# A fifth S5 parameter slot in its own SBUF tensor, and a reordered GpSimd parameter-preparation loop

A Trainium2 kernel in raw Bass, reviewed for correctness before it was run.

## The reference

~~~python
import math
import jax, jax.numpy as jnp
from jax import lax
import numpy as np
D_MODEL = 2048
BATCH = 1
SEQ = 256
DEPTH = 2
CHUNK = 64
EPS = 1e-6
D_MIX = D_MODEL
D_LRU = D_MIX // 2
LRU_BLOCKS = 16
LRU_BLOCK = D_LRU // LRU_BLOCKS
CONV_WIDTH = 4
LRU_C = 8.0
HEAD_DIM = 64
N_Q_HEADS = (D_MIX - D_LRU) // HEAD_DIM
N_KV_HEADS = 2
Q_PER_KV = N_Q_HEADS // N_KV_HEADS
Q_DIM = N_Q_HEADS * HEAD_DIM
KV_DIM = N_KV_HEADS * HEAD_DIM
IN_COLS = 2 * D_LRU + Q_DIM + 2 * KV_DIM
WINDOW = 128
WINDOW_CHUNKS = WINDOW // CHUNK
S5_GROUP = 16
S5_GROUPS = D_MODEL // S5_GROUP
S5_STATE = 64
D_FF = 4 * D_MODEL
N_EVEN = (DEPTH + 1) // 2
N_ODD = DEPTH // 2
NEG_INF = -1e30
kernel_name = "hybrid_rglru_swa_sink_s5_trunk"
def rmsnorm(x, g):
    xf = x.astype(jnp.float32)
    y = xf * lax.rsqrt(jnp.mean(xf * xf, axis=-1, keepdims=True) + EPS) * g.astype(jnp.float32)
    return y.astype(x.dtype)
def _linear_combine(c1, c2):
    a1, b1 = c1
    a2, b2 = c2
    return a1 * a2, a2 * b1 + b2
def causal_depthwise_conv(x, w, b):
    L = x.shape[1]
    xp = jnp.pad(x, ((0, 0), (CONV_WIDTH - 1, 0), (0, 0)))
    y = b + xp[:, 0:L] * w[0]
    for k in range(1, CONV_WIDTH):
        y = y + xp[:, k:k + L] * w[k]
    return y
def rg_lru(x, w_a, b_a, w_x, b_x, lam):
    B_, L, _ = x.shape
    xf = x.astype(jnp.float32)
    xb = xf.reshape(B_, L, LRU_BLOCKS, LRU_BLOCK)
    r = jax.nn.sigmoid(jnp.einsum('blhi,hij->blhj', xb, w_a.astype(jnp.float32)).reshape(B_, L, D_LRU)
                       + b_a.astype(jnp.float32))
    i = jax.nn.sigmoid(jnp.einsum('blhi,hij->blhj', xb, w_x.astype(jnp.float32)).reshape(B_, L, D_LRU)
                       + b_x.astype(jnp.float32))
    log_a = -LRU_C * r * jax.nn.softplus(-lam.astype(jnp.float32))
    a = jnp.exp(log_a)
    u = jnp.sqrt(-jnp.expm1(2.0 * log_a)) * (i * xf)
    _, h = lax.associative_scan(_linear_combine, (a, u), axis=1)
    return h
def swa_sink_attention(q, k, v, q_gain, k_gain, sinks):
    B_, L = q.shape[:2]
    n_chunks = L // CHUNK
    q = rmsnorm(q.astype(jnp.float32), q_gain)
    k = rmsnorm(k.astype(jnp.float32), k_gain)
    v = v.astype(jnp.float32)
    qc = q.reshape(B_, n_chunks, CHUNK, N_KV_HEADS, Q_PER_KV, HEAD_DIM)
    def band(t):
        t = t.reshape(B_, n_chunks, CHUNK, N_KV_HEADS, HEAD_DIM)
        tp = jnp.pad(t, ((0, 0), (WINDOW_CHUNKS - 1, 0), (0, 0), (0, 0), (0, 0)))
        return jnp.concatenate([tp[:, s:s + n_chunks] for s in range(WINDOW_CHUNKS)], axis=2)
    kb, vb = band(k), band(v)
    chunk_idx = jnp.arange(n_chunks)[:, None]
    key_slot = jnp.arange(WINDOW_CHUNKS * CHUNK)[None, :] // CHUNK
    valid = chunk_idx >= (WINDOW_CHUNKS - 1 - key_slot)
    scores = jnp.einsum('bnqkgd,bnjkd->bnkgqj', qc, kb) * (HEAD_DIM ** -0.5)
    scores = jnp.where(valid[None, :, None, None, None, :], scores, NEG_INF)
    sink = sinks.astype(jnp.float32).reshape(N_KV_HEADS, Q_PER_KV)[None, None, :, :, None, None]
    m = jnp.maximum(jnp.max(scores, axis=-1, keepdims=True), sink)
    p = jnp.exp(scores - m)
    denom = jnp.sum(p, axis=-1, keepdims=True) + jnp.exp(sink - m)
    o = jnp.einsum('bnkgqj,bnjkd->bnqkgd', p / denom, vb)
    return o.reshape(B_, L, Q_DIM)
def s5_grouped(u, lam_re, lam_im, log_step, b_re, b_im, c_re, c_im, d_skip):
    B_, L, _ = u.shape
    uf = u.astype(jnp.float32).reshape(B_, L, S5_GROUPS, S5_GROUP)
    lam = lax.complex(lam_re.astype(jnp.float32), lam_im.astype(jnp.float32))
    step = jnp.exp(log_step.astype(jnp.float32))[:, None]
    lam_bar = jnp.exp(lam * step)
    b = lax.complex(b_re.astype(jnp.float32), b_im.astype(jnp.float32))
    b_bar = ((lam_bar - 1.0) / lam)[:, :, None] * b
    bu = jnp.einsum('blgh,gph->blgp', uf.astype(jnp.complex64), b_bar)
    a = jnp.broadcast_to(lam_bar, bu.shape)
    _, h = lax.associative_scan(_linear_combine, (a, bu), axis=1)
    c = lax.complex(c_re.astype(jnp.float32), c_im.astype(jnp.float32))
    y = jnp.real(jnp.einsum('blgp,ghp->blgh', h, c)) \
        + d_skip.astype(jnp.float32).reshape(S5_GROUPS, S5_GROUP) * uf
    return y.reshape(B_, L, D_MODEL)
def setup_inputs(seed: int = 0) -> dict:
    key = jax.random.key(seed)
    ks = jax.random.split(key, 32)
    f32 = jnp.float32
    nrm = lambda k, shape, s: jax.random.normal(k, shape, f32) * s
    x = jax.random.normal(ks[0], (BATCH, SEQ, D_MODEL), f32)
    mix_norm_e = 1.0 + nrm(ks[1], (N_EVEN, D_MODEL), 0.02)
    w_in_e = nrm(ks[2], (N_EVEN, D_MODEL, IN_COLS), D_MODEL ** -0.5)
    conv_w = nrm(ks[3], (N_EVEN, CONV_WIDTH, D_LRU), CONV_WIDTH ** -0.5)
    conv_b = nrm(ks[4], (N_EVEN, D_LRU), 0.01)
    lru_wa = nrm(ks[5], (N_EVEN, LRU_BLOCKS, LRU_BLOCK, LRU_BLOCK), LRU_BLOCK ** -0.5)
    lru_ba = nrm(ks[6], (N_EVEN, D_LRU), 0.01)
    lru_wx = nrm(ks[7], (N_EVEN, LRU_BLOCKS, LRU_BLOCK, LRU_BLOCK), LRU_BLOCK ** -0.5)
    lru_bx = nrm(ks[8], (N_EVEN, D_LRU), 0.01)
    a_pow = jax.random.uniform(ks[9], (N_EVEN, D_LRU), f32, 0.9, 0.999)
    s = a_pow ** (1.0 / LRU_C)
    lru_lambda = jnp.log(s) - jnp.log1p(-s)
    q_gain = 1.0 + nrm(ks[10], (N_EVEN, HEAD_DIM), 0.02)
    k_gain = 1.0 + nrm(ks[11], (N_EVEN, HEAD_DIM), 0.02)
    sinks = nrm(ks[12], (N_EVEN, N_Q_HEADS), 0.5)
    w_out_e = nrm(ks[13], (N_EVEN, D_MIX, D_MODEL), D_MIX ** -0.5)
    mix_norm_o = 1.0 + nrm(ks[14], (N_ODD, D_MODEL), 0.02)
    n_idx = jnp.broadcast_to(jnp.arange(S5_STATE, dtype=f32), (N_ODD, S5_GROUPS, S5_STATE))
    s5_lam_re = -0.5 + nrm(ks[15], (N_ODD, S5_GROUPS, S5_STATE), 0.01)
    s5_lam_im = jnp.pi * n_idx + nrm(ks[16], (N_ODD, S5_GROUPS, S5_STATE), 0.01)
    s5_log_step = jax.random.uniform(ks[17], (N_ODD, S5_GROUPS), f32, math.log(1e-3), math.log(1e-1))
    s5_b_re = nrm(ks[18], (N_ODD, S5_GROUPS, S5_STATE, S5_GROUP), (2 * S5_GROUP) ** -0.5)
    s5_b_im = nrm(ks[19], (N_ODD, S5_GROUPS, S5_STATE, S5_GROUP), (2 * S5_GROUP) ** -0.5)
    s5_c_re = nrm(ks[20], (N_ODD, S5_GROUPS, S5_GROUP, S5_STATE), 0.5)
    s5_c_im = nrm(ks[21], (N_ODD, S5_GROUPS, S5_GROUP, S5_STATE), 0.5)
    s5_d = nrm(ks[22], (N_ODD, D_MODEL), 1.0)
    w_glu = nrm(ks[23], (N_ODD, D_MODEL, 2 * D_MODEL), D_MODEL ** -0.5)
    ffn_norm = 1.0 + nrm(ks[24], (DEPTH, D_MODEL), 0.02)
    w_up = nrm(ks[25], (DEPTH, D_MODEL, D_FF), D_MODEL ** -0.5)
    w_down = nrm(ks[26], (DEPTH, D_FF, D_MODEL), D_FF ** -0.5)
    return {"x": x, "mix_norm_e": mix_norm_e, "w_in_e": w_in_e, "conv_w": conv_w, "conv_b": conv_b,
            "lru_wa": lru_wa, "lru_ba": lru_ba, "lru_wx": lru_wx, "lru_bx": lru_bx,
            "lru_lambda": lru_lambda, "q_gain": q_gain, "k_gain": k_gain, "sinks": sinks,
            "w_out_e": w_out_e, "mix_norm_o": mix_norm_o, "s5_lam_re": s5_lam_re,
            "s5_lam_im": s5_lam_im, "s5_log_step": s5_log_step, "s5_b_re": s5_b_re,
            "s5_b_im": s5_b_im, "s5_c_re": s5_c_re, "s5_c_im": s5_c_im, "s5_d": s5_d,
            "w_glu": w_glu, "ffn_norm": ffn_norm, "w_up": w_up, "w_down": w_down}
def reference(x, mix_norm_e, w_in_e, conv_w, conv_b, lru_wa, lru_ba, lru_wx, lru_bx, lru_lambda,
              q_gain, k_gain, sinks, w_out_e, mix_norm_o, s5_lam_re, s5_lam_im, s5_log_step,
              s5_b_re, s5_b_im, s5_c_re, s5_c_im, s5_d, w_glu, ffn_norm, w_up, w_down):
    B_, L, _ = x.shape
    split_at = [D_LRU, 2 * D_LRU, 2 * D_LRU + Q_DIM, 2 * D_LRU + Q_DIM + KV_DIM]
    for layer in range(DEPTH):
        j = layer // 2
        if layer % 2 == 0:
            h = rmsnorm(x, mix_norm_e[j])
            proj = h @ w_in_e[j]
            x_br, gate_br, q, k, v = jnp.split(proj, split_at, axis=-1)
            x_br = causal_depthwise_conv(x_br, conv_w[j], conv_b[j])
            y_lru = rg_lru(x_br, lru_wa[j], lru_ba[j], lru_wx[j], lru_bx[j], lru_lambda[j]) \
                * jax.nn.gelu(gate_br.astype(jnp.float32))
            y_att = swa_sink_attention(q.reshape(B_, L, N_Q_HEADS, HEAD_DIM),
                                       k.reshape(B_, L, N_KV_HEADS, HEAD_DIM),
                                       v.reshape(B_, L, N_KV_HEADS, HEAD_DIM),
                                       q_gain[j], k_gain[j], sinks[j])
            mixed = jnp.concatenate([y_lru, y_att], axis=-1).astype(x.dtype)
            x = x + mixed @ w_out_e[j]
        else:
            h = rmsnorm(x, mix_norm_o[j])
            y = s5_grouped(h, s5_lam_re[j], s5_lam_im[j], s5_log_step[j], s5_b_re[j], s5_b_im[j],
                           s5_c_re[j], s5_c_im[j], s5_d[j])
            g = jax.nn.gelu(y).astype(x.dtype) @ w_glu[j]
            val, gate = jnp.split(g, 2, axis=-1)
            x = x + val * jax.nn.sigmoid(gate)
        h = rmsnorm(x, ffn_norm[layer])
        x = x + jnp.square(jax.nn.relu(h @ w_up[layer])) @ w_down[layer]
    return x
_drawn_inputs = setup_inputs
def setup_inputs(seed=0):
    import zlib
    import numpy as np
    out = dict(_drawn_inputs(seed))
    spreads = {}
    factors = {'mix_norm_e': 6.058,
     'conv_b': 8.342,
     'lru_ba': 48.781,
     'lru_bx': 46.082,
     'q_gain': 8.0,
     'k_gain': 8.0,
     'sinks': 8.0,
     'mix_norm_o': 184.435,
     's5_lam_re': 200.0,
     'ffn_norm': 8.0}
    for name, (base, spread) in spreads.items():
        noise = np.random.default_rng([zlib.crc32(name.encode()), seed]).standard_normal(out[name].shape)
        drawn = base * np.exp(spread * noise) if base else spread * noise
        out[name] = __import__('jax').numpy.asarray(drawn.astype(out[name].dtype))
    for name, factor in factors.items():
        out[name] = (out[name] * factor).astype(out[name].dtype)
    return out
~~~

## The kernel before

This version passed the check below.

Parts that the change does not touch are left out, as marked.

~~~python
from contextlib import ExitStack, contextmanager
import math
import concourse.bass as bass
from concourse import mybir
F32 = mybir.dt.float32
F32R = mybir.dt.float32r
ACT = mybir.ActivationFunctionType
ALU = mybir.AluOpType
AX = mybir.AxisListType
P = 128
D = 2048
L = 256
KC = D // P
EPS = 1e-6
DL = D // 2
LC = DL // P
NKV = 2
NH = 2 * LC + NKV
HD = 64
CH = 64
NCH = L // CH
QKV0 = 2 * DL
LRU_C = 8.0
FF = 4 * D
QTR = FF // D
UK = 4
NU = KC // UK
TW = 2 * P
NT = 64
TPC = 4
SH = 16
CT = 4
NC4 = L // CT
NSLOT = 4
S_IN, S_OUT, S_DIR, S_COS, S_SIN, S_ALL = 0, 512, 1024, 1280, 1536, 2048
TWO_PI_INV = 1.0 / (2.0 * math.pi)
MAGIC = 1.5 * 2.0 ** 23
PI_HI = 6.28125
PI_MID = 0.0019350051879882812
PI_LO = 2.0 * math.pi - PI_HI - PI_MID
PI_CLAMP = 3.1415925
P_Q = 0
P_KV = P_Q + 4
P_XB = P_KV + 1
P_GT = P_XB + 4
P_OUT = P_GT + 4
P_MLP0 = P_OUT + 8
P_GLU = P_MLP0 + 16 * QTR
P_MLP1 = P_GLU + 16
SLOT_SUM, SLOT_ROOT, SLOT_INV, SLOT_WIDE, SLOT_Q = 1, 2, 3, 4, 5
ATT0 = 6
GATE0 = ATT0 + 2 * LC
G_MIX0, G_MIX1, G_FF0, G_FF1, C_D, C_CW, C_CB = 0, 16, 32, 48, 64, 80, 112
N_PCOL = 120
C_BA, C_BX, C_LAM, C_QG, C_KG = 0, 8, 16, 24, 25
N_PCOL2 = 26
N_PAR = 20
class Tally:
# ... lines 59 to 61 left out
    def value(self):
        return self.start + self.count
    def skip(self, n):
        self.count += n
# ... lines 66 to 80 left out
            t.start, t.count = at + i * k, 0
        yield i
        for (t, k), was in zip(per_trip, seen):
            assert t.seen - was == k, (t.sem, t.seen - was, k)
    for (t, k), at, was in zip(per_trip, entry, seen):
        t.start, t.count, t.seen = at + n * k, 0, was + n * k
def trunk_kernel(nc, x, mix_norm_e, w_in_e, conv_w, conv_b, lru_wa, lru_ba, lru_wx, lru_bx, lru_lambda,
                 q_gain, k_gain, sinks, w_out_e, mix_norm_o, s5_lam_re, s5_lam_im, s5_log_step,
                 s5_b_re, s5_b_im, s5_c_re, s5_c_im, s5_d, w_glu, ffn_norm, w_up, w_down, out):
    w_in, w_out, w_gl = w_in_e[0], w_out_e[0], w_glu[0]
    ctx = ExitStack()
    with ctx:
        def sb(name, shape, dt=F32, on=ctx):
            return on.enter_context(nc.sbuf_tensor(name, shape, dt))
        def sem(name):
            return ctx.enter_context(nc.semaphore(name))
        par_d = nc.dram_tensor("s5_params", (KC, P, S_ALL), F32, kind="Internal").ap()
        u_d = nc.dram_tensor("s5_u", (KC, P, L), F32, kind="Internal").ap()
        y_d = nc.dram_tensor("s5_y_d", (KC, P, L), F32, kind="Internal").ap()
        xT = sb("xT", [P, KC, L])
        with ExitStack() as o:
            slot = sb("slot", [P, NSLOT, S_ALL], on=o)
        A1 = sb("A1", [P, KC, 2 * L], F32R)
        with ExitStack() as o:
            xc = sb("xc", [P, LC, L], on=o)
            lr = sb("lr", [P, LC, L], on=o)
            s5w = sb("s5w", [P, 20, NT], on=o)
            prow = sb("prow", [N_PCOL, P], on=o)
            prow2 = sb("prow2", [N_PCOL2, P], on=o)
            lrow = sb("lrow", [P, P], on=o)
            srow = sb("srow", [1, 2 * NT + 2 * LC], on=o)
        A2 = sb("A2", [P, KC, 2 * L], F32R)
        raw = sb("raw", [P, NU, UK, TW])
        Wh = sb("Wh", [P, NU, UK, TW], F32R)
        Wl = sb("Wl", [P, NU, UK, TW], F32R)
        with ExitStack() as o:
            xin = sb("xin", [P, 2, D], on=o)
        with ExitStack() as o:
            bc = sb("bc", [P, 2, 2, KC * HD], on=o)
            lamp = sb("lamp", [P, 2, NT, CT], on=o)
            ep = sb("ep", [P, 2, NT, CT], on=o)
            t4 = sb("t4", [P, 4, TPC, SH, CT], on=o)
            bp = sb("bp", [P, 2, 2, TPC, SH, CT], on=o)
            ct = sb("ct", [P, 2, 2, TPC, SH], on=o)
            stg = sb("stg", [P, 2, S_ALL], on=o)
            kx = sb("kx", [P, KC, TPC * SH], on=o)
            kd1 = sb("kd1", [P, 2, TPC, SH], on=o)
        with ExitStack() as o:
            us = sb("us", [P, KC, TPC, NC4], on=o)
            us2 = sb("us2", [P, 4, TPC, NC4], on=o)
            ab = sb("ab", [P, 2, 2, TPC, 2, NC4], on=o)
            zb = sb("zb", [P, 2, TPC, 2, NC4], on=o)
            pp = sb("pp", [P, 2, 2, TPC, 2, NC4 + 1], on=o)
            yb = sb("yb", [P, 2, TPC, NC4], on=o)
            yt = sb("yt", [P, 3, L], on=o)
            uc = sb("uc", [P, 2, 2, CT, NC4], on=o)
            rss = sb("rss", [P, NC4], on=o)
        with ExitStack() as o:
            lt = sb("lt", [P, LC, L], on=o)
        qT = sb("qT", [P, LC, L])
        kvT = sb("kvT", [P, 2, L])
        with ExitStack() as o:
            li = sb("li", [P, LC, L], on=o)
        xb = sb("xb", [P, LC, L + 3])
        gT = sb("gT", [P, LC, L])
        wax = sb("wax", [P, 2, LC, P])
        with ExitStack() as o:
            la = sb("la", [P, LC, L], on=o)
        pb = sb("pb", [P, 2, NCH, P])
        pt = sb("pt", [P, 2, NCH, P])
        kd = sb("kd", [P, NKV, L])
        vw = sb("vw", [P, 3, P])
        rsel = sb("rsel", [NH, NH, HD])
        cross = sb("cross", [P, 2, 2, L])
        sq = sb("sq", [P, 2, L])
        ss = sb("ss", [P, 2, L])
        rs = sb("rs", [P, L])
        nv = sb("nv", [P, L])
        nw = sb("nw", [P, L])
        xsq = sb("xsq", [P, 2])
        ident = sb("ident", [P, P])
        ones = sb("ones", [P, P])
        hsel = sb("hsel", [P, 34])
        pcol = sb("pcol", [P, N_PCOL])
        pcol2 = sb("pcol2", [P, N_PCOL2])
        lcol = sb("lcol", [P, 2, NT])
        scol = sb("scol", [P, NT + LC])
        rot1 = sb("rot1", [P, 2, NT])
        rot4 = sb("rot4", [P, 2, NT])
        rho = sb("rho", [P, NT])
        rho4 = sb("rho4", [P, NT])
        lam = sb("lam", [P, 2, NT])
        coef = sb("coef", [P, 2, NT])
        dcol = sb("dcol", [P, NT])
        idm = sb("idm", [P, SH])
        jm = sb("jm", [P, CT])
        ls = sb("ls", [P, 6, LC])
        am = sb("am", [P, 2, 6, NCH])
        ps = ctx.enter_context(nc.psum_tensor("ps", [P, 4, 512], F32))
        px = ctx.enter_context(nc.psum_tensor("px", [P, 4, 512], F32))
        x_loaded = [sem(f"x_loaded{i}") for i in range(4)]
        gain_loaded = sem("gain_loaded")
# ... lines 183 to 190 left out
        bc_loaded = sem("bc_loaded")
        slot_loaded = [sem(f"slot_loaded{s}") for s in range(NSLOT)]
        stg_stored = [sem(f"stg_stored{s}") for s in range(2)]
        kd_stored = sem("kd_stored")
# ... lines 195 to 255 left out
        ct_ready = sem("ct_ready")
        bp_ready = sem("bp_ready")
        win_mm = sem("win_mm")
        win_ready = sem("win_ready")
# ... lines 260 to 282 left out
        kshift = bc.rearrange("p w k (c n) -> p (w k) c n", c=KC)
        kdir = stg.rearrange("p b (c n) -> p (b c) n", n=TPC * HD)
        identg = ident.rearrange("p (t g h) -> p g t h", t=TPC, g=2)
        def steps_of(c):
            return slice(TPC * c, TPC * c + TPC)
        def win_bank():
            return px[:, 0, :]
        def ct_bank():
            return px[:, 2, 0:2 * HD].rearrange("p (k n) -> p k n", k=2)
        def k_bank():
            return px[:, 1, 0:HD].rearrange("p (t h) -> p t h", t=TPC)
        def v_bank():
            return px[:, 0, :].rearrange("p (t k n) -> p t k n", t=TPC, k=2)
        def y_bank():
            return px[:, 2, 0:L].rearrange("p (t n) -> p t n", t=TPC)
        def rho_bank():
            return px[:, 1, :].rearrange("p (t k n) -> p t k n", t=TPC, k=2)
        def g_bank():
            return px[:, 3, :].rearrange("p (t k n) -> p t k n", t=TPC, k=2)
        def glu_unit(u):
            s, h = divmod(u, 2)
            return s, (P_GLU + h) % 2
        def cos_of(c):
            return slot[:, c % NSLOT, S_COS:S_SIN].rearrange("p (t n) -> p t n", t=TPC).unsqueeze(2)\
                .to_broadcast([P, TPC, 2, NC4])
        def sin_of(c):
            return slot[:, c % NSLOT, S_SIN:S_ALL].rearrange("p (t k n) -> p t k n", t=TPC, k=2)
        root18 = pb[0:NH, 0].rearrange("p n q -> p (n q)")[:, 0:L]
        def squares_of(j, c):
            return pt[:, j % 2].rearrange("p n q -> p (n q)")[:, c * L:c * L + L]
        def wide_root(half):
            return px[:, half // 2, (half % 2) * L:(half % 2) * L + L]
        def out_before(j):
            return {6: range(5), 7: range(5, 6), 8: range(6, 8)}[j]
        def sum_bank(n):
            return px[:, 0 if n == 3 else 3, 0:L]
        def prepared_at(c):
            return 4 + 41 * c // 15
        def gain(col):
            return pcol[:, bass.ds(col, 1)]
        def double_pairs(eng, n_pairs, body, *per_pair, first=0, last=0):
            for j in range(first):
                body(j, j % 2)
            mid = (n_pairs - first - last) // 2
            if mid:
                with trips(eng, mid, *per_pair) as i:
                    body(i * 2 + first, 0)
                    body(i * 2 + (first + 1), 1)
# ... lines 331 to 333 left out
        def _(sp):
# ... lines 335 to 366 left out
            sp.wait_ge(zeroed, 1)
            for k, w in enumerate((lru_wa, lru_wx)):
                for h in range(2):
                    half = slice(64 * h, 64 * h + 64)
                    sp.dma_start(wax[half, k, :, half],
                                  w[0].rearrange("(c h) i j -> h i c j", h=2)[h]).then_inc(wax_loaded, 16)
                load_pair(P_Q + 3 + k, w_in, 0, (3 + k) * TW + QKV0)
            with sp.Fori(0, 8) as j:
                load_pair(j + P_XB, w_in, 0, j * TW)
            for j in range(8):
                load_pair(P_OUT + j, w_out, 0, j * TW, turn=2)
            load_mlp(P_MLP0, 0, QTR - 1)
            g = P_MLP0 + 16 * (QTR - 1)
            with sp.Fori(0, 8) as j:
                load_pair(j + g, w_up[0], 0, j * TW + (QTR - 1) * D)
            for j in range(2):
                load_pair(g + 8 + j, w_down[0], (QTR - 1) * D, j * TW)
            sp.wait_ge(unit_done, (g + 8) * NU)
            def load_slot(c):
                if c >= NSLOT:
                    sp.wait_ge(s5_y, c - NSLOT + 1)
                sp.dma_start(slot[:, c % NSLOT, :], par_d[c]).then_inc(slot_loaded[c % NSLOT], 16)
            sp.wait_ge(kd_stored, 16)
            for j in range(2, 8):
                load_pair(g + 8 + j, w_down[0], (QTR - 1) * D, j * TW)
                if j - 2 < NSLOT:
                    load_slot(j - 2)
            def load_glu(u):
                s, h = divmod(u, 2)
                sp.wait_ge(lo_split, P_GLU * NU + u - NU + 1)
                src = w_gl[s * UK * P:(s + 1) * UK * P, h * D:h * D + TW]
                sp.dma_start(raw[:, u % NU], src.rearrange("(c p) n -> p c n", p=P)).then_inc(landed[u % NU], 16)
            def load_third(s):
                sp.wait_ge(lo_split, (P_GLU + 1) * NU + s + 1)
                src = w_gl[s * UK * P:(s + 1) * UK * P, TW:2 * TW]
                sp.dma_start(raw[:, s], src.rearrange("(c p) n -> p c n", p=P)).then_inc(landed[s], 16)
            for u in range(2 * NU):
                load_glu(u)
            for c in range(KC):
                sp.wait_ge(s5_ge, c + 1)
                sp.dma_start(y_d[c].rearrange("(t q) (j n) -> (q j) t n", t=TPC, j=CT), yb[:, c % 2])\
                    .then_inc(y_stored[c % 2], 16)
                if c + NSLOT < KC:
                    load_slot(c + NSLOT)
                sp.wait_ge(y_stored[c % 2], 16 * (c // 2 + 1))
                if c >= 3:
# ... lines 413 to 430 left out
        def _(pe):
            mm = nc.tensor.matmul
            pe.wait_ge(consts, 1)
            pe.wait_ge(gain_loaded, 16)
# ... lines 435 to 445 left out
            def first_unit(u):
# ... lines 447 to 449 left out
                for t in range(2):
                    for c in range(UK):
                        k = s * UK + c
                        cols = slice(t * P, t * P + P)
                        wide = lambda: mm(ps[:, 2 * h + t, :], Wh[:, u % NU, c, cols], A1[:, k, :],
                                          start=(k == 0), stop=(k == KC - 1))
                        half = lambda: mm(ps[:, 2 * h + t, 0:L], Wl[:, u % NU, c, cols], A1[:, k, 0:L],
                                          start=False, stop=False)
                        if k == KC - 1:
                            half()
                            last = wide()
                        else:
                            wide()
                            last = half()
                last.then_inc(unit_done, 1)
            def pair(g, d, A, ready=None, base=0, per_unit=0, turn=0, beside=None):
# ... lines 466 to 468 left out
                for s in range(NU):
# ... lines 470 to 472 left out
                    for t in range(2):
                        for c in range(UK):
                            n = s * UK + c
                            k = (n + turn * UK) % KC
                            cols = slice(t * P, t * P + P)
                            wide = lambda: mm(ps[:, b + t, :], Wh[:, s, c, cols], A[:, k, :],
                                              start=(n == 0), stop=(n == KC - 1))
                            half = lambda: mm(ps[:, b + t, 0:L], Wl[:, s, c, cols], A[:, k, 0:L],
                                              start=False, stop=False)
                            if n == KC - 1:
                                half()
                                last = wide()
                            else:
                                wide()
                                last = half()
# ... lines 488 to 490 left out
            def channel_sum(n):
                pe.wait_ge(squared, 8 * n)
                mm(sum_bank(n), ones[:, :], ss[:, 0], start=True, stop=False)
                mm(sum_bank(n), ones[:, :], ss[:, 1], start=False, stop=True).then_inc(rms_sum, 1)
            def phase(g0, n, A, **ready):
                def body(j, d):
                    pair(j + g0, (g0 + d) % 2, A, **ready)
                double_pairs(pe, n, body)
            def parameters():
# ... lines 500 to 507 left out
                for g in range(2):
                    mm(row[64 * g:64 * g + 64, 274:274 + NT], ones[0:1, 0:64], steps[:, g], start=True, stop=True)
                    last = mm(row[64 * g:64 * g + 64, 274 + NT:274 + NT + LC], ones[0:1, 0:64], snk[:, g],
                              start=True, stop=True)
                last.then_inc(par_t, 1)
# ... lines 513 to 528 left out
            for a in range(2):
                last = mm(sum_bank(1)[:, bass.ts(a, P)], ones[:, :], sq[:, a, 0:P], start=True, stop=True)
            last.then_inc(rms_sum, 1)
            def head_sums(j):
                pe.wait_ge(qk_sq, j + 1)
                for c in range(2 if j < 4 else 1):
                    i = 2 * j + c
                    last = mm(px[0:NH, 3, L:2 * L], hsel[:, 16 - 2 * i:16 - 2 * i + NH], squares_of(j, c),
                              start=(i == 0), stop=(i == LC))
                last.then_inc(qk_sum, 1)
# ... lines 539 to 552 left out
            def scores(i):
# ... lines 554 to 558 left out
                for n in range(NCH):
                    for h in range(2):
                        half = slice(64 * h, 64 * h + 64)
                        k0 = max(n - 1, 0) * CH
                        nk = P if n else CH
                        last = mm(px[half, i % 2, n * P:n * P + nk], qT[half, i, n * CH:n * CH + CH],
                                  kd[half, i // 4, k0:k0 + nk], start=True, stop=True)
                last.then_inc(scored, 1)
            def transpose_probs(i):
# ... lines 568 to 570 left out
                for n in range(NCH):
                    nk = P if n else CH
                    last = nc.tensor.transpose(px[0:nk, 2, n * P:n * P + P], pb[:, i % 2, n, 0:nk], ident[:, :])
                last.then_inc(p_t, 1)
            def weigh_values(i):
# ... lines 576 to 578 left out
                for n in range(NCH):
                    for h in range(2):
                        nk = P if n else CH
                        last = mm(px[64 * h:64 * h + 64, 3, n * CH:n * CH + CH],
                                  vw[0:nk, max(n - 1, 0), 64 * (i // 4):64 * (i // 4) + 64],
                                  pt[0:nk, i % 2, n, 64 * h:64 * h + 64], start=True, stop=True)
                last.then_inc(att_o, 1)
            def gates(c):
# ... lines 587 to 592 left out
                for k in range(2):
                    last = mm(px[:, c % 2, k * L:k * L + L], wax[:, k, c, :], xc[:, c, :], start=True, stop=True)
                last.then_inc(gates_mm, 1)
            def beside(n):
# ... lines 597 to 623 left out
            def s5_c_columns(c):
# ... lines 625 to 628 left out
                for k in range(2):
                    for g in range(2):
                        last = mm(ct_bank()[64 * g:64 * g + 64, k, :], craw[:, k, c, :], identg[:, g], start=True, stop=True)
                last.then_inc(ct_mm, 1)
            def s5_b_rows(c):
                pe.wait_ge(bp_ready, c + 1)
                if c >= 1:
                    pe.wait_ge(win_ready, c)
                for t in range(TPC):
                    for k in range(2):
                        for g in range(2):
                            own = slice(64 * g, 64 * g + 64)
                            n = (2 * t + k) * HD
                            last = mm(win_bank()[own, n:n + HD], bp[own, c % 2, k, t].rearrange("p h j -> p (h j)"),
                                      ident[own, own], start=True, stop=True)
                last.then_inc(win_mm, 1)
            def s5_kernels(c):
# ... lines 646 to 648 left out
                for t in range(TPC):
                    for k in range(2):
                        for g in range(2):
                            own = slice(64 * g, 64 * g + 64)
                            last = mm(k_bank()[own, t, :], bp[own, c % 2, k, t].rearrange("p h j -> p (h j)"),
                                      ct[own, c % 2, k, t, :], start=(k == 0), stop=(k == 1))
                last.then_inc(k_mm, 1)
            def prepare(n):
# ... lines 657 to 662 left out
            def mlp(g0, a1_at, a1_unit, a2_at, norm, last_hook=None, hook=None):
# ... lines 664 to 669 left out
                if hook:
                    for q in range(QTR - 1):
# ... lines 672 to 674 left out
                        for j in range(8):
                            down(j, j % 2, q)
                            hook(q * 16 + 8 + j)
                else:
                    double_pairs(pe, 8, up, first=2)
                    double_pairs(pe, 8, down)
                    with pe.Fori(1, QTR - 1) as q:
                        double_pairs(pe, 8, lambda j, d: up(j, d, q, False))
                        double_pairs(pe, 8, lambda j, d: down(j, d, q))
                double_pairs(pe, 8, lambda j, d: up(j, d, QTR - 1, False))
                def last_down(j, d):
                    if last_hook and isinstance(j, int):
                        last_hook(j)
                    down(j, d, QTR - 1)
                double_pairs(pe, 8, last_down, last=2 if last_hook else 0)
            mlp(P_MLP0, 8, 2, 16, 2, hook=prepare)
            def s5_in(c):
                pe.wait_ge(us_ready, c + 1)
                pe.wait_ge(slot_loaded[c % NSLOT], 16 * (c // NSLOT + 1))
                if c >= 1:
                    pe.wait_ge(s5_rot, c)
                for t in range(TPC):
                    for k in range(2):
                        for g in range(2):
                            own = slice(64 * g, 64 * g + 64)
                            n = S_IN + (2 * t + k) * HD
                            last = mm(v_bank()[own, t, k, :], slot[own, c % NSLOT, n:n + HD], us2[own, c % 4, t, :],
                                      start=True, stop=True)
                last.then_inc(s5_v, 1)
            def s5_out(c):
                pe.wait_ge(s5_p, c + 1)
                if c >= 1:
                    pe.wait_ge(s5_ge, c)
                direct = slot[:, c % NSLOT, S_DIR:S_COS].rearrange("p (t n) -> p t n", t=TPC)
                for t in range(TPC):
                    for g in range(2):
                        own = slice(64 * g, 64 * g + 64)
                        mm(y_bank()[own, t, :], direct[own, t], us2[own, c % 4, t, :], start=True, stop=False)
                    for k, w, m in ((0, 0, 0), (0, 1, 1), (1, 1, 0), (1, 0, 1)):
                        for g in range(2):
                            own = slice(64 * g, 64 * g + 64)
                            n = S_OUT + (2 * t + k) * HD
                            last = mm(y_bank()[own, t, :], slot[own, c % NSLOT, n:n + HD], pp[own, c % 2, w, t, m, 0:NC4],
                                      start=False, stop=((k, m) == (1, 1)))
                last.then_inc(s5_y, 1)
            channel_sum(3)
            pe.wait_ge(rms_var, 3)
            def glu_piece(n):
                u, t = divmod(n, 2)
                s, d = glu_unit(u)
                if n == 0:
                    pe.wait_ge(pair_read, P_GLU)
                if t == 0:
                    pe.wait_ge(lo_split, P_GLU * NU + u + 1)
                    pe.wait_ge(a2_ready, 48 + UK * (s + 1))
                for c in range(UK):
                    k = s * UK + c
                    cols = slice(t * P, t * P + P)
                    wide = lambda: mm(ps[:, 2 * d + t, :], Wh[:, u % NU, c, cols], A2[:, k, :],
                                      start=(k == 0), stop=(k == KC - 1))
                    half = lambda: mm(ps[:, 2 * d + t, 0:L], Wl[:, u % NU, c, cols], A2[:, k, 0:L],
                                      start=False, stop=False)
                    if k == KC - 1:
                        half()
                        last = wide()
                    else:
                        wide()
                        last = half()
# ... lines 743 to 772 left out
        def _(act):
# ... lines 774 to 844 left out
            def softmax_exp(i):
# ... lines 846 to 849 left out
                for n in range(NCH):
                    nk = P if n else CH
                    fn(pb[:, d, n, 0:nk], px[:, d, n * P:n * P + nk], ACT.Exp, bias=am[:, d, 1, n:n + 1],
                       scale=HD ** -0.5, accum_out=am[:, d, 2, n:n + 1])
                fn(am[:, d, 3, :], am[:, d, 1, :], ACT.Exp, bias=scol[:, NT + i:NT + i + 1]).then_inc(expd, 1)
            def copy_probs(i):
# ... lines 856 to 991 left out
            def s5_gelu(c):
                act.wait_ge(s5_y, c + 1)
                if c >= 2:
                    act.wait_ge(y_stored[c % 2], 16 * (c // 2))
                fn(yb[:, c % 2], y_bank(), ACT.Gelu_apprx_tanh).then_inc(s5_ge, 1)
            def s5_high(c):
                act.wait_ge(y_loaded[c % 3], 16 * (c // 3 + 1))
# ... lines 999 to 1042 left out
        def _(dve):
# ... lines 1044 to 1125 left out
            W = [s5w[:, k, :] for k in range(20)]
# ... lines 1127 to 1130 left out
            S = [ls[:, k, :] for k in range(6)]
# ... lines 1132 to 1264 left out
            def beside(n):
# ... lines 1266 to 1269 left out
                if n == SLOT_SUM:
                    dve.wait_ge(qk_sum, 5)
                    ts(nv[0:NH, :], px[0:NH, 3, L:2 * L], 1.0 / HD, EPS, ALU.mult, ALU.add).then_inc(qk_var, 1)
                    dve.wait_ge(v_t, 1)
                    nc.vector.tensor_copy(vw[:, :, :], px[:, 2, 0:3 * P].rearrange("p (w n) -> p w n", w=3))\
# ... lines 1275 to 1312 left out
            for g in range(P_XB, P_OUT):
                j = g - P_XB
                dest = xb[:, 2 * j:2 * j + 2, 3:3 + L] if j < 4 else gT[:, 2 * j - 8:2 * j - 6, :]
                pair(g, g % 2, beside=lambda s: beside(j * NU + s))
                tt(dest, cross[:, g % 2], rs2, ALU.mult).then_inc(xb_ready if j < 4 else g_ready, 1)
            for c in range(0, LC, 4):
                h = slice(c, c + 4)
# ... lines 1320 to 1382 left out
            def s5_rotate(c):
# ... lines 1384 to 1386 left out
                tt(ab[:, c % 2, 0], v_bank(), cos_of(c), ALU.mult)
                tt(ab[:, c % 2, 1], v_bank(), sin_of(c), ALU.mult).then_inc(s5_rot, 1)
            def s5_scan(c):
                dve.wait_ge(s5_z, c + 1)
# ... lines 1391 to 1398 left out
                tt(pp[:, c % 2, 0, :, :, 1:NC4 + 1], g_bank(), cos_of(c), ALU.mult)
                tt(pp[:, c % 2, 1, :, :, 1:NC4 + 1], g_bank(), sin_of(c), ALU.mult).then_inc(s5_p, 1)
            s5_rotate(0)
            dve.wait_ge(pp_zero, 1)
# ... lines 1403 to 1432 left out
        def _(pool):
# ... lines 1434 to 1461 left out
            for col, src in ((C_QG, q_gain), (C_KG, k_gain)):
                for h in range(2):
                    pool.dma_start(prow2[col:col + 1, h * HD:h * HD + HD], src).then_inc(par_loaded, 16)
            pool.dma_start(lrow[0:NT, :], s5_lam_re[0].rearrange("(j g) p -> j (g p)", g=2)).then_inc(par_loaded, 16)
            pool.dma_start(lrow[NT:P, :], s5_lam_im[0].rearrange("(j g) p -> j (g p)", g=2)).then_inc(par_loaded, 16)
            pool.dma_start(srow[0:1, 0:2 * NT], s5_log_step).then_inc(par_loaded, 16)
            pool.dma_start(srow[0:1, 2 * NT:], sinks).then_inc(par_loaded, 16)
            nc.gpsimd.memset(wax[:, :, :, :], 0.0).then_inc(zeroed, 1)
            nc.gpsimd.tensor_copy(rsel[:, :, :], ident[0:NH, 0:NH].unsqueeze(2).to_broadcast([NH, NH, HD]))\
                .then_inc(zeroed, 1)
            def zero_squares():
# ... lines 1473 to 1482 left out
            for j in range(4):
                c = slice(2 * j, 2 * j + 2)
                pool.wait_ge(xb_ready, j + 1)
                def column(k):
                    return pcol[:, k + 2 * j:k + 2 * j + 2].unsqueeze(2).to_broadcast([P, 2, L])
                link(tt(xc[:, c], xb[:, c, 0:L], column(C_CW), ALU.mult))
                for k in range(1, 4):
# ... lines 1490 to 1507 left out
            pool.dma_start(dcol[CT - 1::CT, :], s5_d[0].rearrange("(t q) -> q t", q=2 * SH), allow_slow_non_contiguous=True)\
                .then_inc(d_loaded, 16)
            nc.gpsimd.memset(stg[:, :, S_DIR:S_COS], 0.0).then_inc(d_zero, 1)
            norm_squares(2, 0)
            def product(out_re, out_im, a, b):
# ... lines 1513 to 1519 left out
            def power(i):
                return [lamp[:, k, :, i - 1] for k in range(2)]
            def weight(j):
                return [ep[:, k, :, j] for k in range(2)]
            pool.wait_ge(s5_small, 1)
            for k in range(2):
# ... lines 1526 to 1533 left out
            pool.wait_ge(d_loaded, 16)
            def b_powers(c):
                if c >= 2:
                    pool.wait_ge(win_mm, c - 1)
                    pool.wait_ge(k_mm, c - 1)
                braws = [braw[:, k, steps_of(c)].unsqueeze(3).to_broadcast([P, TPC, SH, CT]) for k in range(2)]
                weights = [ep[:, k, steps_of(c)].unsqueeze(2).to_broadcast([P, TPC, SH, CT]) for k in range(2)]
                link(tt(t4[:, 0], braws[0], weights[0], ALU.mult))
                link(tt(t4[:, 1], braws[1], weights[1], ALU.mult))
                link(tt(t4[:, 2], braws[0], weights[1], ALU.mult))
                link(tt(t4[:, 3], braws[1], weights[0], ALU.mult))
                tt(bp[:, c % 2, 0], t4[:, 0], t4[:, 1], ALU.subtract)
                tt(bp[:, c % 2, 1], t4[:, 2], t4[:, 3], ALU.add).then_inc(bp_ready, 1)
                if c >= 2:
                    pool.wait_ge(kx_ready, c - 1)
                tt(kd1[:, c % 2], idm[:, :].unsqueeze(1).to_broadcast([P, TPC, SH]),
                   dcol[:, steps_of(c)].unsqueeze(2).to_broadcast([P, TPC, SH]), ALU.mult).then_inc(kd1_ready, 1)
            def turns(c):
                if c >= 2:
                    pool.wait_ge(stg_stored[c % 2], 16 * (c // 2))
                cos = stg[:, c % 2, S_COS:S_SIN].rearrange("p (t n) -> p t n", t=TPC)
                sin = stg[:, c % 2, S_SIN:S_ALL].rearrange("p (t k n) -> p t k n", t=TPC, k=2)
                half = t4.rearrange("p w t h j -> p w (t h j)")
                tmp = [half[:, w, 0:TPC * NC4 // 2].rearrange("p (t n) -> p t n", t=TPC) for w in range(4)]
                tt_copy = nc.gpsimd.tensor_copy
                tt_copy(cos[:, :, 0], rot4[:, 0, steps_of(c)])
                link(tt_copy(sin[:, :, 0, 0], rot4[:, 1, steps_of(c)]))
                n = 1
                while n < NC4:
                    c0, s0 = cos[:, :, 0:n], sin[:, :, 0, 0:n]
                    ct_, st_ = [v[:, :, n - 1:n].to_broadcast([P, TPC, n]) for v in (cos, sin[:, :, 0])]
                    link(tt(tmp[0][:, :, 0:n], c0, ct_, ALU.mult))
                    link(tt(tmp[1][:, :, 0:n], s0, st_, ALU.mult))
                    link(tt(tmp[2][:, :, 0:n], s0, ct_, ALU.mult))
                    link(tt(tmp[3][:, :, 0:n], c0, st_, ALU.mult))
                    tt(cos[:, :, n:2 * n], tmp[0][:, :, 0:n], tmp[1][:, :, 0:n], ALU.subtract)
                    link(tt(sin[:, :, 0, n:2 * n], tmp[2][:, :, 0:n], tmp[3][:, :, 0:n], ALU.add))
                    n *= 2
                link(nc.gpsimd.tensor_scalar(sin[:, :, 1], sin[:, :, 0], -1.0, None, ALU.mult))
            def c_powers(c):
                pool.wait_ge(ct_ready, c + 1)
                cs = [ct[:, c % 2, k].unsqueeze(3).to_broadcast([P, TPC, SH, CT]) for k in range(2)]
                ls_ = [lamp[:, k, steps_of(c)].unsqueeze(2).to_broadcast([P, TPC, SH, CT]) for k in range(2)]
                to = stg[:, c % 2, S_OUT:S_DIR].rearrange("p (t k h i) -> p t k h i", t=TPC, k=2, i=CT)
                link(tt(t4[:, 0], cs[0], ls_[0], ALU.mult))
                link(tt(t4[:, 1], cs[1], ls_[1], ALU.mult))
                link(tt(t4[:, 2], cs[1], ls_[0], ALU.mult))
                link(tt(t4[:, 3], cs[0], ls_[1], ALU.mult))
                tt(to[:, :, 0], t4[:, 0], t4[:, 1], ALU.add)
                tt(to[:, :, 1], t4[:, 2], t4[:, 3], ALU.subtract).then_inc(wout_ready, 1)
            def store(c):
                pool.wait_ge(win_ready, c + 1)
                pool.wait_ge(wout_ready, c + 1)
                pool.dma_start(par_d[c], stg[:, c % 2, :]).then_inc(stg_stored[c % 2], 16)
            for c in range(KC):
                b_powers(c)
                turns(c)
                c_powers(c)
                store(c)
            pool.wait_ge(ct_mm, KC)
            nc.gpsimd.memset(kshift, 0.0).then_inc(d_zero, 1)
            pool.wait_ge(d_zero, 3)
            pool.wait_ge(kx_ready, KC)
            for i in range(CT):
                for j in range(i + 1):
                    pool.dma_start(kshift[j::CT, i], kx[CT - 1 - i + j::CT]).then_inc(kd_shifted, 16)
            for b in range(2):
                pool.wait_ge(stg_stored[b], 16 * (KC // 2))
            pool.wait_ge(kd_shifted, 16 * 10)
            for i in range(CT):
                last = nc.gpsimd.tensor_copy(kdir.rearrange("p c (n i) -> p i c n", i=CT)[:, i], kshift[:, i])
            link(last)
            pool.dma_start(par_d[:, :, S_DIR:S_COS].rearrange("c p n -> p c n"), kdir).then_inc(kd_stored, 16)
            pool.wait_ge(kd_stored, 16)
            nc.gpsimd.memset(pp[:, :, :, :, :, 0:1], 0.0).then_inc(pp_zero, 1)
            def input_rows(i):
                b = i % 2
                pool.wait_ge(u_stored[b], 16 * (i // 2 + 1))
                if i >= 2:
# ... lines 1613 to 1625 left out
            def s5_input(c):
# ... lines 1627 to 1629 left out
                pool.wait_ge(u_loaded[i % 2], 16 * (i // 2 + 1))
                tt(us2[:, c % 4], us[:, c], rss[:, :].unsqueeze(1).to_broadcast([P, TPC, NC4]), ALU.mult).then_inc(us_ready, 1)
            def s5_turned(c):
                pool.wait_ge(s5_rot, c + 1)
# ... lines 1634 to 1651 left out
_INS = ["x", "mix_norm_e", "w_in_e", "conv_w", "conv_b", "lru_wa", "lru_ba", "lru_wx", "lru_bx", "lru_lambda",
        "q_gain", "k_gain", "sinks", "w_out_e", "mix_norm_o", "s5_lam_re", "s5_lam_im", "s5_log_step",
        "s5_b_re", "s5_b_im", "s5_c_re", "s5_c_im", "s5_d", "w_glu", "ffn_norm", "w_up", "w_down"]
_OUTS = [((1, L, D), "float32")]
def kernel(**inputs):
# ... lines 1657 to 1662 left out
    for name in _INS:
        a = _np.ascontiguousarray(inputs[name])
        arrays[f"in_{name}_dram"] = a
        args.append(nc.dram_tensor(f"in_{name}_dram", a.shape, _mybir.dt.from_np(a.dtype), kind="ExternalInput").ap())
    for i, (shape, dtype) in enumerate(_OUTS):
        dt = _mybir.dt.from_np(_np.dtype(dtype))
        args.append(nc.dram_tensor(f"out_{i}_dram", shape, dt, kind="ExternalOutput").ap())
    trunk_kernel(nc, *args)
    r = _run(nc, [arrays], core_ids=[0])
    got = tuple(r.results[0][f"out_{i}_dram"] for i in range(len(_OUTS)))
    return got[0]
~~~

## The change

The S5 phase gets five parameter slots instead of four, so that SP can prefetch one chunk further ahead. The first four slots keep sharing the storage of `A1`, and the fifth is a separate tensor, `slot_last`; `slot_of(c)` hides the split from all users. In the preparation loop the GpSimd engine computes the next chunk's `b_powers` before it waits for the current chunk's `c_powers`, so the PE receives its `bp` operands earlier. A wait on `bp_ready` keeps the shared scratch `t4` safe under the new order.

~~~diff
--- before.py
+++ after.py
@@ -30,9 +30,9 @@
 TPC = 4
 SH = 16
 CT = 4
 NC4 = L // CT
-NSLOT = 4
+NSLOT = 5
 S_IN, S_OUT, S_DIR, S_COS, S_SIN, S_ALL = 0, 512, 1024, 1280, 1536, 2048
 TWO_PI_INV = 1.0 / (2.0 * math.pi)
 MAGIC = 1.5 * 2.0 ** 23
 PI_HI = 6.28125
@@ -98,9 +98,9 @@
         u_d = nc.dram_tensor("s5_u", (KC, P, L), F32, kind="Internal").ap()
         y_d = nc.dram_tensor("s5_y_d", (KC, P, L), F32, kind="Internal").ap()
         xT = sb("xT", [P, KC, L])
         with ExitStack() as o:
-            slot = sb("slot", [P, NSLOT, S_ALL], on=o)
+            slot = sb("slot", [P, NSLOT - 1, S_ALL], on=o)
         A1 = sb("A1", [P, KC, 2 * L], F32R)
         with ExitStack() as o:
             xc = sb("xc", [P, LC, L], on=o)
             lr = sb("lr", [P, LC, L], on=o)
@@ -157,8 +157,9 @@
         rs = sb("rs", [P, L])
         nv = sb("nv", [P, L])
         nw = sb("nw", [P, L])
         xsq = sb("xsq", [P, 2])
+        slot_last = sb("slot_last", [P, S_ALL])
         ident = sb("ident", [P, P])
         ones = sb("ones", [P, P])
         hsel = sb("hsel", [P, 34])
         pcol = sb("pcol", [P, N_PCOL])
@@ -301,13 +302,15 @@
             return px[:, 3, :].rearrange("p (t k n) -> p t k n", t=TPC, k=2)
         def glu_unit(u):
             s, h = divmod(u, 2)
             return s, (P_GLU + h) % 2
+        def slot_of(c):
+            return slot[:, c % NSLOT, :] if c % NSLOT < NSLOT - 1 else slot_last[:, :]
         def cos_of(c):
-            return slot[:, c % NSLOT, S_COS:S_SIN].rearrange("p (t n) -> p t n", t=TPC).unsqueeze(2)\
+            return slot_of(c)[:, S_COS:S_SIN].rearrange("p (t n) -> p t n", t=TPC).unsqueeze(2)\
                 .to_broadcast([P, TPC, 2, NC4])
         def sin_of(c):
-            return slot[:, c % NSLOT, S_SIN:S_ALL].rearrange("p (t k n) -> p t k n", t=TPC, k=2)
+            return slot_of(c)[:, S_SIN:S_ALL].rearrange("p (t k n) -> p t k n", t=TPC, k=2)
         root18 = pb[0:NH, 0].rearrange("p n q -> p (n q)")[:, 0:L]
         def squares_of(j, c):
             return pt[:, j % 2].rearrange("p n q -> p (n q)")[:, c * L:c * L + L]
         def wide_root(half):
@@ -384,9 +387,9 @@
             sp.wait_ge(unit_done, (g + 8) * NU)
             def load_slot(c):
                 if c >= NSLOT:
                     sp.wait_ge(s5_y, c - NSLOT + 1)
-                sp.dma_start(slot[:, c % NSLOT, :], par_d[c]).then_inc(slot_loaded[c % NSLOT], 16)
+                sp.dma_start(slot_of(c), par_d[c]).then_inc(slot_loaded[c % NSLOT], 16)
             sp.wait_ge(kd_stored, 16)
             for j in range(2, 8):
                 load_pair(g + 8 + j, w_down[0], (QTR - 1) * D, j * TW)
                 if j - 2 < NSLOT:
@@ -697,25 +700,25 @@
                     for k in range(2):
                         for g in range(2):
                             own = slice(64 * g, 64 * g + 64)
                             n = S_IN + (2 * t + k) * HD
-                            last = mm(v_bank()[own, t, k, :], slot[own, c % NSLOT, n:n + HD], us2[own, c % 4, t, :],
+                            last = mm(v_bank()[own, t, k, :], slot_of(c)[own, n:n + HD], us2[own, c % 4, t, :],
                                       start=True, stop=True)
                 last.then_inc(s5_v, 1)
             def s5_out(c):
                 pe.wait_ge(s5_p, c + 1)
                 if c >= 1:
                     pe.wait_ge(s5_ge, c)
-                direct = slot[:, c % NSLOT, S_DIR:S_COS].rearrange("p (t n) -> p t n", t=TPC)
+                direct = slot_of(c)[:, S_DIR:S_COS].rearrange("p (t n) -> p t n", t=TPC)
                 for t in range(TPC):
                     for g in range(2):
                         own = slice(64 * g, 64 * g + 64)
                         mm(y_bank()[own, t, :], direct[own, t], us2[own, c % 4, t, :], start=True, stop=False)
                     for k, w, m in ((0, 0, 0), (0, 1, 1), (1, 1, 0), (1, 0, 1)):
                         for g in range(2):
                             own = slice(64 * g, 64 * g + 64)
                             n = S_OUT + (2 * t + k) * HD
-                            last = mm(y_bank()[own, t, :], slot[own, c % NSLOT, n:n + HD], pp[own, c % 2, w, t, m, 0:NC4],
+                            last = mm(y_bank()[own, t, :], slot_of(c)[own, n:n + HD], pp[own, c % 2, w, t, m, 0:NC4],
                                       start=False, stop=((k, m) == (1, 1)))
                 last.then_inc(s5_y, 1)
             channel_sum(3)
             pe.wait_ge(rms_var, 3)
@@ -1571,8 +1574,9 @@
                     n *= 2
                 link(nc.gpsimd.tensor_scalar(sin[:, :, 1], sin[:, :, 0], -1.0, None, ALU.mult))
             def c_powers(c):
                 pool.wait_ge(ct_ready, c + 1)
+                pool.wait_ge(bp_ready, min(c + 2, KC))
                 cs = [ct[:, c % 2, k].unsqueeze(3).to_broadcast([P, TPC, SH, CT]) for k in range(2)]
                 ls_ = [lamp[:, k, steps_of(c)].unsqueeze(2).to_broadcast([P, TPC, SH, CT]) for k in range(2)]
                 to = stg[:, c % 2, S_OUT:S_DIR].rearrange("p (t k h i) -> p t k h i", t=TPC, k=2, i=CT)
                 link(tt(t4[:, 0], cs[0], ls_[0], ALU.mult))
@@ -1584,11 +1588,13 @@
             def store(c):
                 pool.wait_ge(win_ready, c + 1)
                 pool.wait_ge(wout_ready, c + 1)
                 pool.dma_start(par_d[c], stg[:, c % 2, :]).then_inc(stg_stored[c % 2], 16)
+            b_powers(0)
             for c in range(KC):
-                b_powers(c)
                 turns(c)
+                if c + 1 < KC:
+                    b_powers(c + 1)
                 c_powers(c)
                 store(c)
             pool.wait_ge(ct_mm, KC)
             nc.gpsimd.memset(kshift, 0.0).then_inc(d_zero, 1)
~~~

## The check

The check is the build for the chip, then a run in the instruction-level simulator with its race detector on. The run must end, and the outputs must be finite and agree with the reference within bounds. The ways it can end:

A. it passes
B. a data race: two accesses to the same memory (SBUF, PSUM or DRAM) that nothing orders, a PSUM bank conflict among them
C. a semaphore race: a wait that different increments can meet, or an increment or clear that is not ordered with a wait and can change what the wait sees
D. deadlock or hang: instructions wait on each other for ever, whether the build finds the cycle, the simulator stops, or the run times out
E. NaN or inf turns up in an output or on the way
F. wrong values: finite, but they differ from the reference by more than the check allows
G. a read of memory that was never written or still holds another tile's data, or an access out of bounds
H. the build refuses the kernel: no space, an operand or instruction that the hardware rules do not allow, or a check of the builder such as low-precision accumulation
I. the chip stops the program with an error

## The review, before the run

**Space.** `slot` keeps `NSLOT - 1` = 4 rows, 32 KiB, exactly the size of `A1` whose address it shares. `slot_last` adds 8 KiB after `xsq`. The lasting tensors sum to 131072 bytes through `Wl` and about 76600 after it, roughly 207700 in all. The Trainium skill's SBUF page gives about 208 KiB (212992 bytes) usable, so this fits with about 5 KB spare. The large overlay groups end at 50688 and 50560 bytes past `Wl`. `slot_last` starts near 62568, so it aliases nothing.

**Slot indexing and counts.**
- Every visible use goes through `slot_of(c)`: load, cos, sin, `s5_in`, `direct` and `s5_out`. `c` is a Python integer, since it already indexes the list `slot_loaded`.
- The first loop has `j - 2` = 0..5 and loads chunks 0..4. The main loop loads `c + 5` for c = 0..10. That makes 16 loads.
- `16 * (c // NSLOT + 1)` matches five semaphores. Two loads never share one in flight, because chunk c+5 waits `s5_y` ≥ c+1 and `s5_out(c)` follows the wait on that slot's load.
- The DVE reads cos and sin before `s5_p`, and `s5_out` waits on `s5_p`. So `s5_y` also covers the vector reads.
- `us2[:, c % 4]` is not tied to `NSLOT`. Its reuse cannot have depended on the old slot depth, since `s5_in(c)` itself needs `us2` of chunk c.

**Scratch `t4`.** `turns(c)` ends in `link`, so `b_powers(c + 1)` may overwrite. `b_powers(c + 1)` ends with unlinked reads, and `c_powers(c)` now waits `bp_ready` ≥ c+2. For c=0 that is 2, after `b_powers(0)` and `b_powers(1)`. For c=15 it is 16, already met. `store(c)` waits `wout_ready` before `turns(c + 1)` writes `t4`.

**`bp` and `kd1`.** `b_powers(c + 1)` waits `win_mm`, `k_mm` and `kx_ready` ≥ c. These cover chunk c−1, the previous user of that parity.

**Early `b_powers(1)`.** It no longer follows `store(0)`, and it has no PE wait of its own.
- `bp[:, 1]` lies at 26624..28672 past `Wl`, over `wax` and the last 96 bytes of `gT`.
- The `stg` memset already wrote 33792..34816, which includes most of the part of `wax` that the last gate matmul reads. The earlier passing order must therefore have retired the gates by then.
- `bp[:, 0]` covers most of `gT` chunk 7, so that chunk's readers had finished too.
- `kd1[:, 1]` lies on the same `rsel` head pair as `kd1[:, 0]`.

**Deadlock.** The new edge makes `c_powers(c)` and `store(c)` depend on chunk c−1's kernels and `kx`. Those need `ct` of chunk c−1, which at most needs `c_powers(c-3)`. That is behind Pool in program order, so no cycle forms. The last trip skips `b_powers`.

**Least trusted place.** The copy into `ct[:, c % 2]` is not shown. It must follow `c_powers(c-2)`. Formerly `bp_ready` ≥ c implied that `c_powers(c-2)` had finished, so a copier without its own wait could have been ordered through the PE. That implication is now gone, and such a copier would race.

The visible style argues against a missing wait. `b_powers` waits on both `win_mm` and `k_mm`, and `pool.wait_ge(ct_mm, KC)` repeats what `ct_ready` already gave. The matching write into `stg` S_IN could not have relied on the old order, which only proved chunk c−3 stored. It must carry its own `stg_stored` wait, and `ct` most likely has one on `wout_ready`.

**Numerics.** No formula changes, and no new read of unwritten bytes appears: each load fills all 2048 columns of its slot.

Chances: A 79, B 10, C 1, D 3, E 1, F 1, G 1, H 3, I 1.

Forecast: A

## The result

The version passed the check.

## An earlier try

An earlier version of this change failed with a data race:

~~~text
RaceCondition: Single-core race (core 0)
WRITE(t4) without proper synchronization with prior op READ(t4) which is Pool instruction #181, but this WRITE is only synchronized with Pool instructions through #180.
Prior Instruction I-15218 :  PL TensorTensor wait:S[pool_seq]>=123 out=[dt.float32@bp_set+512:[[1024, 128], [1, 256]]] in=[dt.float32@t4_set:[[1024, 128], [1, 256]], dt.float32@t4_set+256:[[1024, 128], [1, 256]]] op=AluOpType.subtract 
Current Instruction I-15222 :  PL TensorTensor wait:S[ct_ready]>=1 out=[dt.float32@t4_set:[[1024, 128], [1, 256]]] in=[dt.float32@ct_set:[[256, 128], [1, 64], [0, 4]], dt.float32@lamp_set:[[512, 128], [4, 4], [0, 16], [1, 4]]] op=AluOpType.mult  update:S[pool_seq]++1
~~~

From that version to this one:

~~~diff
--- before.py
+++ after.py
@@ -1569,18 +1569,19 @@
                     link(tt(tmp[1][:, :, 0:n], s0, st_, ALU.mult))
                     link(tt(tmp[2][:, :, 0:n], s0, ct_, ALU.mult))
                     link(tt(tmp[3][:, :, 0:n], c0, st_, ALU.mult))
                     tt(cos[:, :, n:2 * n], tmp[0][:, :, 0:n], tmp[1][:, :, 0:n], ALU.subtract)
                     link(tt(sin[:, :, 0, n:2 * n], tmp[2][:, :, 0:n], tmp[3][:, :, 0:n], ALU.add))
                     n *= 2
                 link(nc.gpsimd.tensor_scalar(sin[:, :, 1], sin[:, :, 0], -1.0, None, ALU.mult))
             def c_powers(c):
                 pool.wait_ge(ct_ready, c + 1)
+                pool.wait_ge(bp_ready, min(c + 2, KC))
                 cs = [ct[:, c % 2, k].unsqueeze(3).to_broadcast([P, TPC, SH, CT]) for k in range(2)]
                 ls_ = [lamp[:, k, steps_of(c)].unsqueeze(2).to_broadcast([P, TPC, SH, CT]) for k in range(2)]
                 to = stg[:, c % 2, S_OUT:S_DIR].rearrange("p (t k h i) -> p t k h i", t=TPC, k=2, i=CT)
                 link(tt(t4[:, 0], cs[0], ls_[0], ALU.mult))
                 link(tt(t4[:, 1], cs[1], ls_[1], ALU.mult))
                 link(tt(t4[:, 2], cs[1], ls_[0], ALU.mult))
                 link(tt(t4[:, 3], cs[0], ls_[1], ALU.mult))
                 tt(to[:, :, 0], t4[:, 0], t4[:, 1], ALU.add)
                 tt(to[:, :, 1], t4[:, 2], t4[:, 3], ALU.subtract).then_inc(wout_ready, 1)
~~~

## Which parts matter

Each of these was run through the same check:

- the change without its part at lines 34 to 34 (from `NSLOT = 4`) of the kernel before: passed the check
- the change without its part at lines 1575 to 1591 (from `cs = [ct[:, c % 2, k].unsqueeze(3).to_broadcast([P, TPC, SH, CT]) for `) of the kernel before: passed the check

## Why

**Shared scratch `t4`.** This was the riskiest place, and the earlier try decides it.
- Both `b_powers` and `c_powers` form four products in `t4` and then read them into their outputs. The two instructions that read them are not wrapped in `link`.
- In the old order `turns(c)` came after `b_powers(c)`. Its `link(tt_copy(sin[:, :, 0, 0], ...))` stood between those reads and the next write of `t4`.
- The new order puts `b_powers(c + 1)` directly before `c_powers(c)`, whose first instruction writes `t4[:, 0]`.

The earlier try had this order without the new wait, and the detector stopped it.
- The late write carries `wait:S[ct_ready]>=1` and reads `ct_set` at offset 0. That is the first product of `c_powers(0)`.
- The prior read is a `subtract` into `bp_set+512`. One parity of `bp` is 2 × 256 = 512 elements, so this is `bp[:, 1, 0]`, written by `b_powers(1)`.

The one added line, `pool.wait_ge(bp_ready, min(c + 2, KC))`, closes it.
- `bp_ready` rises on the `add`, which follows the `subtract`, so the wait covers both reads.
- At c = 0 it asks for 2, which `b_powers(0)` and `b_powers(1)` give. At c = 14 it asks for 16.
- At c = 15 no `b_powers` follows, and `min` keeps the value at 16. A bare `c + 2` would ask for 17 out of 16 increments and never be met (not run).
- A wait for `c + 1` would already be met by `b_powers(c)` and would leave the race open (not run).

The other neighbours of `t4` are ordered by lines already present. `turns(c)` ends in a linked `tensor_scalar` before `b_powers(c + 1)` writes. `store(c)` waits `wout_ready` ≥ c + 1 before `turns(c + 1)` writes.

**`bp` one chunk ahead.** `b_powers(c + 1)` reuses the parity of chunk c − 1. Its own waits become `win_mm` ≥ c and `k_mm` ≥ c, which cover chunk c − 1's matmuls.

**Slots.**
- `slot_of` sends residues 0 to 3 to `slot` and residue 4 to `slot_last`. All uses shown go through it.
- SP loads chunks 0 to 4 first, then `c + 5` for c = 0 to 10, which makes 16 loads.
- Chunk n ≥ 5 waits `s5_y` ≥ n − 4, so the previous user's `s5_out` is done.
- A use left as `slot[:, c % NSLOT, ...]` would index row 4 of a four-row tensor (not run).

**Space.** `slot` keeps the 32 KiB of `A1`. By the sizes shown, `slot_last` spans roughly 62600 to 70800 bytes past `Wl`, beyond the overlay groups. The tensors sum to about 207700 bytes, and the build accepted them.

**The two halves.** With `NSLOT` left at 4 the version passed. With the added wait and the loop reorder left out it passed too. Neither half needs the other, and the wait is needed only because of the reorder.

**Not settled.** The copies into `ct[:, c % 2]` and into `stg`'s S_IN columns are in lines left out. The run shows that something orders them, but not which line does. No run shows a time.

## On a chip

No timing is shown, so whether the deeper prefetch or the earlier `bp` saves anything on a chip is open. The Trainium skill's GPSIMD Engine Reference says each Q7 core goes on to the next instruction once its own share of the last one is done, so whether the earlier try's `t4` race would have given wrong numbers on silicon is also not shown.

## The review in hindsight

The forecast was right. The deciding step was in the `t4` paragraph: "`b_powers(c + 1)` ends with unlinked reads, and `c_powers(c)` now waits `bp_ready` ≥ c+2." That names the same pair of accesses that the detector reported in the earlier try, and the same line that ordered them. Checking the value at c = 0 and c = 15 also closed the hang that a bare `c + 2` would have made.

Its least trusted place was the copy into `ct`, in lines left out. It correctly saw that `bp_ready` ≥ c no longer implies a finished `c_powers(c-2)`. The pass shows the copy is ordered by something else.

One step rests on lines left out. The review says "`kd1[:, 1]` lies on the same `rsel` head pair as `kd1[:, 0]`". By the sizes shown, `kd1[:, 0]` lies on `rsel` indices 13 and 14, and `kd1[:, 1]` on 14 and 15. Both reach the pair of heads 14 and 15, so the step holds if one instruction reads that pair, but the lines that read `rsel` are left out. The passing run covers it.

The `bp[:, 1]` overlay argument leaned on the old version having passed rather than on a line. That is weaker than the rest, though nothing contradicted it.

## What to carry to other kernels

When steps on one engine are reordered, list every scratch buffer they share and find what separates the last reads of one step from the first write of its new neighbour. A linked instruction in the old neighbour may have been the only fence, as it was in the lines shown for `t4` between `b_powers` and `turns`. When a wait is added to replace it, count its value on the first and last trips, and check that the increment sits on the last of the reads it has to cover or on a later compute instruction of that engine.
